# A change to a kernel

A Trainium2 kernel in Tile. Each change is traced through the code before it is run; then its result is given, and at the end why.

## The inputs

From the reference program:

~~~python
D_MODEL = 2048
BATCH = 1
SEQ = 256
DEPTH = 1
P_DIM = 256
EPS = 1e-6
NEG = -1e30
BRANCH_WIDTH = 2048
N_BRANCH = 3
A_INNER = BRANCH_WIDTH
A_HEAD_DIM = 64
A_HEADS = A_INNER // A_HEAD_DIM
A_GROUPS = 8
A_STATE = 128
A_CONV = 4
A_CONV_CH = A_INNER + 2 * A_GROUPS * A_STATE
A_CHUNK = 128
B_HEADS = 16
B_KV_HEADS = 4
B_HEAD_DIM = BRANCH_WIDTH // B_HEADS
B_KV_DIM = B_KV_HEADS * B_HEAD_DIM
CMP_LEN = 32
CMP_STRIDE = 16
CMP_HIDDEN = 256
SEL_LEN = 64
SEL_TOPK = 16
SEL_LOCAL = 2
WINDOW = 512
Q_BLOCK = 128
C_HEADS = 8
C_HEAD_DIM = BRANCH_WIDTH // C_HEADS
C_CHUNK = 128
ROPE_BASE = 10000.0
IN_SIZES = (
    A_INNER, A_INNER, A_GROUPS * A_STATE, A_GROUPS * A_STATE, A_HEADS,
    BRANCH_WIDTH, B_KV_DIM, B_KV_DIM, B_KV_DIM, B_KV_DIM, B_KV_DIM, B_KV_DIM, 3 * B_HEADS, BRANCH_WIDTH,
    BRANCH_WIDTH, BRANCH_WIDTH, BRANCH_WIDTH, BRANCH_WIDTH,
    N_BRANCH * D_MODEL,
)
IN_DIM = sum(IN_SIZES)
kernel_name = 'hybrid_ssd_nsa_retention_block'
~~~

The reference program's inputs, by name, type and shape:

~~~text
x: float32 [1, 256, 2048]
p: float32 [1, 1, 256, 256]
norm_pre: float32 [1, 2048]
norm_post: float32 [1, 2048]
w_in: float32 [1, 2048, 27728]
conv_w: float32 [1, 4, 4096]
conv_b: float32 [1, 4096]
dt_bias: float32 [1, 32]
a_log: float32 [1, 32]
d_skip: float32 [1, 32]
ssm_norm: float32 [1, 2048]
cmp_pe: float32 [1, 2, 32, 128]
cmp_w1: float32 [1, 2, 4096, 256]
cmp_w2: float32 [1, 2, 256, 128]
ret_norm: float32 [1, 2048]
w_branch: float32 [1, 3, 2048, 2048]
w_out: float32 [1, 2048, 2048]
ple_proj: float32 [1, 256, 2048]
ple_gate: float32 [1, 2048, 2048]
ple_norm: float32 [1, 2048]
~~~

## The kernel

This version passes the check below. Parts that the changes do not touch are left out, as marked.

~~~python
from contextlib import ExitStack
import numpy as np
import concourse.bass as bass
import concourse.tile as tile
from concourse import mybir
F32 = mybir.dt.float32
F32R = mybir.dt.float32r
AF = mybir.ActivationFunctionType
ALU = mybir.AluOpType
AX = mybir.AxisListType
P = 128
D = 2048
KT = D // P
T = 256
EPS = 1e-6
NEG = -1e30
CH = 512
OFF = dict(xa=0, za=2048, ba=4096, ca=5120, dta=6144, q=6176, kc=8224, vc=8736, ks=9248, vs=9760,
           kw=10272, vw=10784, gb=11296, zb=11344, qc=13392, kcc=15440, vcc=17488, zc=19536, gm=21584)
def plan():
    s = []
    def add(kind, n):
        s.extend(((kind, n), j) for j in range(4))
    def mix(a, b):
        for j in range(4):
            s.append((a, j))
            s.append((b, j))
    for kind, cnt in (("ba", 2), ("ca", 2), ("xa", 4), ("za", 4)):
        for n in range(cnt):
            add(kind, n)
            if kind == "ba" and n == 0:
                s.append((("sm", 0), 0))
    for n in range(4):
        add("gmA", n)
        add("wA", n)
    add("kc", 0)
    add("vc", 0)
    mix(("ks", 0), ("cmp", 0))
    mix(("vs", 0), ("cmp", 1))
    add("kw", 0)
    add("vw", 0)
    for n in range(4):
        add("q", n)
        add("zb", n)
    for n in range(4):
        add("gmB", n)
        add("wB", n)
    for n in range(4):
        add("qc", n)
        add("kcc", n)
        add("vcc", n)
    for n in range(4):
        add("zc", n)
    for n in range(4):
        add("gmC", n)
    for n in range(4):
        add("wC", n)
    for n in range(4):
        add("wo", n)
    s.append((("pp", 0), 0))
    s.append((("pp", 0), 1))
    for n in range(4):
        add("pg", n)
    return s
POOL = {(("pp", 0), 1), (("pg", 0), 0), (("pg", 0), 1)}
class K:
    pass
DEBUG = False
def build(ctx, tc, I, out, HB=4, WARM=10):
    nc = tc.nc
    ST = plan()
    SM = ST.index((("sm", 0), 0))
    PC = [p for p in ST if p != (("sm", 0), 0)]
    const = ctx.enter_context(tc.tile_pool(name="const", bufs=1))
    big = ctx.enter_context(tc.tile_pool(name="big", bufs=1))
    stream = ctx.enter_context(tc.tile_pool(name="stream", bufs=1))
    work = ctx.enter_context(tc.tile_pool(name="work", bufs=1))
    psum = ctx.enter_context(tc.tile_pool(name="psum", bufs=1, space=bass.MemoryType.PSUM))
    ctx.enter_context(tc.manual_schedule())
    _n = [0]
    def nm(x):
        _n[0] += 1
        return f"{x}_{_n[0]}"
    def W(tag, shape, bufs=2, dt=F32):
        return work.tile(shape, dt, name=nm(tag), tag=tag, bufs=bufs)
    def BIG(tag, shape, dt=F32):
        return big.tile(shape, dt, name=nm(tag), tag=tag, bufs=1)
    def PS(tag, shape, bufs):
        return psum.tile(shape, F32, name=nm(tag), tag=tag, bufs=bufs)
    def mmbank():
        return PS("mm", [P, CH], 3)
    def tpbank(shape):
        return PS("tp", shape, 2)
    def bgbank(shape):
        return PS("bg", shape, 3)
    mm = nc.tensor.matmul
    def mm1(o, lhsT, rhs):
        mm(o, lhsT, rhs, start=True, stop=True)
    def cp(o, i, **kw):
        nc.scalar.activation(o, i, AF.Copy, **kw)
    def tt(o, a_, b_, op, eng=None):
        (eng or nc.vector).tensor_tensor(out=o, in0=a_, in1=b_, op=op)
    def bcm(ap, n):
        return ap.unsqueeze(1).to_broadcast([ap.shape[0], n, ap.shape[1]])
    def bcl(ap, n):
        return ap.unsqueeze(2).to_broadcast([ap.shape[0], ap.shape[1], n])
    cst = const.tile([P, I["cst"].shape[1]], F32, name="cst")
    vec = const.tile([P, I["vec"].shape[1]], F32, name="vec")
    npre = const.tile([P, KT], F32, name="npre")
    nc.scalar.dma_start(npre, I["npre"])
    def views(t_, table):
        r = K()
        o = 0
        for n, shp in table:
            w = int(np.prod(shp))
            ap = t_[:, o:o + w]
            if len(shp) == 2:
                ap = ap.rearrange("p (a b) -> p a b", a=shp[0])
            setattr(r, n, ap)
            o += w
        return r
    CP = views(cst, CST)
    V = views(vec, VEC)
    ident = CP.ident
    mhalf = const.tile([P, 1], F32, name="mhalf")
    nc.vector.memset(mhalf, -0.5)
    ones = const.tile([P, 1], F32, name="ones")
    nc.vector.memset(ones, 1.0)
    def rsqrt(dst, src, n):
        w = src.shape[-1]
        t = W("rs", [P, w], 2)
        nc.vector.tensor_scalar(t, src, 1.0 / n, EPS, ALU.mult, ALU.add)
        tt(dst, t, mhalf.to_broadcast([P, w]), ALU.pow, nc.gpsimd)
    def tr(dst, src, k=P):
        nc.tensor.transpose(dst, src, ident[0:k, 0:k])
    raw, hi_, lo_ = {}, {}, {}
    NH = 2 * len(PC)
    def load(s):
        raw[s] = stream.tile([P, 4 * CH], F32, name=nm("raw"), tag="raw", bufs=3)
        if s >= 4:
            nc.sync.dma_start(raw[s], I["wst"][s])
            return
        step = 1 if s == 0 else 2
        for k in range(0, 4, step):
            kk = slice(4 * s + k, 4 * s + k + step)
            nc.sync.dma_start(xtr[:, kk, :], I["xT"][:, kk, :])
            nc.sync.dma_start(raw[s][:, k * CH:(k + step) * CH], I["wst"][s][:, k * CH:(k + step) * CH])
    def split_hi(h):
        hi_[h] = stream.tile([P, 2 * CH], F32R, name=nm("hi"), tag="hi", bufs=HB)
        cp(hi_[h], raw[h // 2][:, (h % 2) * 2 * CH:(h % 2 + 1) * 2 * CH])
    def split_lo(h):
        lo_[h] = stream.tile([P, 2 * CH], F32R, name=nm("lo"), tag="lo", bufs=HB)
        tt(lo_[h], raw[h // 2][:, (h % 2) * 2 * CH:(h % 2 + 1) * 2 * CH], hi_[h].bitcast(F32), ALU.subtract,
           nc.gpsimd if PC[h // 2] in POOL and h % 2 else None)
    xh = BIG("xh", [P, KT, T], F32R)
    xl = BIG("xl", [P, KT, T], F32R)
    xtr = BIG("yh", [P, KT, T])
    xsq = BIG("yl", [P, KT, T])
    ssq = BIG("y", [P, 2, T])
    wz = W("u1", [P, CH], 2, mybir.dt.bfloat16)
    nc.vector.memset(wz, 0.0)
    wps = bgbank([P, CH])
    for i in range(WARM):
        mm(wps, wz[:, 0:P], wz, start=True, stop=True)
    def first_split(h):
        hi_[h] = stream.tile([P, 2 * CH], F32R, name=nm("hi"), tag="hi", bufs=HB)
        lo_[h] = stream.tile([P, 2 * CH], F32R, name=nm("lo"), tag="lo", bufs=HB)
        for k in range(2):
            kk = 2 * h + k
            cp(xh[:, kk, :], xtr[:, kk, :], scale=npre[:, kk:kk + 1])
            nc.vector.scalar_tensor_tensor(xl[:, kk, :], xtr[:, kk, :], npre[:, kk:kk + 1], xh[:, kk, :].bitcast(F32),
                                           ALU.mult, ALU.subtract)
            r = raw[h // 2][:, ((h % 2) * 2 + k) * CH:((h % 2) * 2 + k + 1) * CH]
            sl = slice(k * CH, (k + 1) * CH)
            cp(hi_[h][:, sl], r)
            tt(lo_[h][:, sl], r, hi_[h][:, sl].bitcast(F32), ALU.subtract)
    rstd = const.tile([P, 2], F32, name="rstd")
    rsc = const.tile([P, 2], F32, name="rsc")
    qsc = const.tile([P, 2, 8], F32, name="qsc")
    ksc = const.tile([P, 2, 8], F32, name="ksc")
    strir = const.tile([P, P], F32R, name="strir")
    rk = [rstd[:, t:t + 1] for t in range(2)]
    def square(h):
        nc.scalar.activation(xsq[:, 2 * h:2 * h + 2, :], xtr[:, 2 * h:2 * h + 2, :], AF.Square)
        if h:
            tt(ssq, xsq[:, 0:2, :] if h == 1 else ssq, xsq[:, 2 * h:2 * h + 2, :], ALU.add, nc.gpsimd)
    def g_stats():
        ps = bgbank([P, 2])
        for t in range(2):
            for i in range(2):
                mm(ps[:, t:t + 1], ssq[:, i, t * P:(t + 1) * P], ones, start=i == 0, stop=i == 1)
        yield
        rsqrt(rstd, ps, D)
        nc.vector.tensor_scalar_mul(rsc, rstd, 128.0 ** -0.5)
        for t in range(2):
            nc.vector.tensor_scalar_mul(qsc[:, t, :], CP.xi[:, t, :], rk[t])
            nc.vector.tensor_scalar_mul(ksc[:, t, :], CP.gneg[:, t, :], rk[t])
        cp(strir, CP.stri)
    sg = const.tile([P, 2, 48], F32, name="sg")
    dt = const.tile([P, 2, 32], F32, name="dt")
    a = const.tile([P, 2, 32], F32, name="a")
    ahl = const.tile([P, 2, 2, 32], F32R, name="ahl")
    dend = const.tile([P, 32], F32, name="dend")
    eacs = const.tile([P, 32], F32, name="eacs")
    S = K()
    S.ev = {}
    done = set()
    def sm_load():
        S.wsr = stream.tile([P, KT, 80], F32, name="wsr", tag="raw", bufs=3)
        nc.sync.dma_start(S.wsr, I["ws"])
    def sm_split():
        S.ws = BIG("mg", [P, 2, KT, 80], F32R)
        cp(S.ws[:, 0], S.wsr)
        tt(S.ws[:, 1], S.wsr, S.ws[:, 0].bitcast(F32), ALU.subtract)
    def sm_mm():
        S.smp = mmbank()
        for k in range(KT):
            for i, (x_, w_) in enumerate(((xh, 0), (xh, 1), (xl, 0))):
                mm(S.smp[0:80, 0:T], S.ws[:, w_, k, :], x_[:, k, :], start=(k == 0 and i == 0),
                   stop=(k == KT - 1 and i == 2))
    def g_small():
        yield
        sT = W("u1", [80, T], 2)
        cp(sT, S.smp[0:80, 0:T])
        yield
        pst = tpbank([P, 2, 80])
        for t in range(2):
            tr(pst[:, t, :], sT[:, t * P:(t + 1) * P], 80)
        yield
        v = W("dtv", [P, 2, 32], 1)
        for t in range(2):
            nc.vector.scalar_tensor_tensor(v[:, t, :], pst[:, t, 0:32], rk[t], V.dtb, ALU.mult, ALU.add)
            nc.scalar.activation(sg[:, t, :], pst[:, t, 32:80], AF.Sigmoid, scale=rk[t])
        e = W("dte", [P, 2, 32], 1)
        nc.vector.scalar_tensor_tensor(e, v, -1.0, v, ALU.mult, ALU.min)
        nc.scalar.activation(e, e, AF.Exp)
        ea = W("dta", [P, 32], 1)
        nc.scalar.activation(ea, V.alog, AF.Exp)
        z = W("dtz", [P, 2, 32], 1)
        nc.vector.tensor_scalar_add(z, e, 2.0)
        nc.vector.reciprocal(z, z)
        nc.vector.tensor_mul(z, z, e)
        w2 = W("dtw", [P, 2, 32], 1)
        nc.vector.tensor_mul(w2, z, z)
        pl = W("dtp", [P, 2, 32], 1)
        nc.vector.tensor_scalar_mul(pl, w2, 1.0 / 17.0)
        for c in (15, 13, 11, 9, 7, 5, 3):
            nc.vector.scalar_tensor_tensor(pl, pl, 1.0 / c, w2, ALU.add, ALU.mult)
        nc.vector.scalar_tensor_tensor(pl, pl, 1.0, z, ALU.add, ALU.mult)
        nc.vector.tensor_scalar_max(v, v, 0.0)
        nc.vector.scalar_tensor_tensor(dt, pl, 2.0, v, ALU.mult, ALU.add)
        for t in range(2):
            nc.vector.scalar_tensor_tensor(a[:, t, :], ea, -1.0, dt[:, t, :], ALU.mult, ALU.mult)
        cp(ahl[:, 0], a)
        tt(ahl[:, 1], a, ahl[:, 0].bitcast(F32), ALU.subtract)
        for _ in range(5):
            yield
        ps = bgbank([P, 2, 32])
        mm1(ps[:, 0, :], CP.stri, a[:, 0, :])
        mm1(ps[:, 1, :], CP.tri, a[:, 1, :])
        yield
        nc.scalar.activation(dend, ps[:, 0, :], AF.Exp)
        nc.scalar.activation(eacs, ps[:, 1, :], AF.Exp)
    def evac_raw(ps, scale):
        r = W("ev", [P, CH], 4)
        cp(r, ps, scale=scale)
        return r
    def to_T(rows, pair):
        tp = tpbank([P, 2, T])
        for jj in range(2):
            for t in range(2):
                c0 = (2 * pair + jj) * P
                tr(tp[:, jj, t * P:(t + 1) * P], rows[t][:, c0:c0 + P])
        return tp
    def evs(kind, n):
        return [S.ev[kind, n, t] for t in range(2)]
    def conv_ct(cv, tp, ct, jj):
        nc.scalar.activation(cv[:, jj, :], tp[:, jj, :], AF.Identity, scale=V.cw[:, ct, 3:4], bias=V.cb[:, ct:ct + 1])
        for j in (2, 1, 0):
            sh = 3 - j
            nc.vector.scalar_tensor_tensor(cv[:, jj, sh:], tp[:, jj, :T - sh], V.cw[:, ct, j:j + 1], cv[:, jj, sh:],
                                           ALU.mult, ALU.add)
    def g_ba(n):
        if n == 0:
            S.BC = BIG("yl", [P, 16, T])
            S.misc = BIG("mg", [P, 2, D])
            S.y = BIG("y", [P, 2, D])
            S.Bn = S.misc[:, 1, 0:1024].rearrange("p (g n) -> p g n", g=8)
        rows = evs("ba", n)
        yield from conv4(rows, 16 + 4 * n, S.BC[:, 4 * n:4 * n + 4, :])
        tp = tpbank([P, 4, P])
        for g in range(4):
            tr(tp[:, g, :], S.BC[:, 4 * n + g, 0:P])
        yield
        cp(S.Bn[:, 4 * n:4 * n + 4, :], tp)
    def conv4(rows, ct0, dest):
        for pr in range(2):
            tp = to_T(rows, pr)
            yield
            cv = W("u1", [P, 2, T], 2)
            for jj in range(2):
                conv_ct(cv, tp, ct0 + 2 * pr + jj, jj)
            if pr == 1:
                yield
                yield
            nc.scalar.activation(dest[:, 2 * pr:2 * pr + 2, :], cv, AF.Silu)
            yield
        yield
        yield
    def g_ca(n):
        rows = evs("ca", n)
        yield from conv4(rows, 24 + 4 * n, S.BC[:, 8 + 4 * n:12 + 4 * n, :])
        S.CB = S.misc[:, 0, :].rearrange("p (c g l) -> p c g l", c=2, g=8)
        for c in range(2):
            csl = slice(c * P, (c + 1) * P)
            ps = bgbank([P, 4, P])
            for g in range(4):
                mm1(ps[:, g, :], S.BC[:, 4 * n + g, csl], S.BC[:, 8 + 4 * n + g, csl])
            yield
            tt(S.CB[:, c, 4 * n:4 * n + 4, :], ps, bcm(CP.tri, 4), ALU.mult)
            if c == 0:
                yield
    def g_xa(n):
        rows = evs("xa", n)
        hsl = slice(8 * n, 8 * n + 8)
        ysl = slice(n * CH, (n + 1) * CH)
        yv = [S.y[:, c, ysl] for c in range(2)]
        yvh = [v.rearrange("p (h d) -> p h d", h=8) for v in yv]
        xs = [W("u2", [P, 2, T], 2) for _ in range(2)]
        asg = {}
        Ms = {}
        def prep(c, gi):
            if gi == 0:
                asg[c, gi] = [W("u4", [P, 4, P], 2, F32R) for _ in range(2)]
            else:
                g_ = W("gate", [P, 2, 4, P], 1, F32R)
                asg[c, gi] = [g_[:, 0], g_[:, 1]]
            g4 = 4 * (2 * n + gi)
            for i in range(2):
                tt(asg[c, gi][i], bcl(ahl[:, i, c, g4:g4 + 4].bitcast(F32), P), bcm(CP.tri, 4), ALU.mult, nc.gpsimd)
        def seg(c, gi):
            p_ = bgbank([P, 4, P])
            for i in range(2):
                mm(p_, strir, asg[c, gi][i], start=i == 0, stop=i == 1)
            return p_
        def decay(c, gi, p_):
            M = Ms[c, gi] = W("u5", [P, 4, P], 2)
            nc.scalar.activation(M, p_, AF.Exp)
            tt(M, M, bcm(S.CB[:, c, 2 * n + gi, :], 4), ALU.mult)
        def ydiag(c):
            yd = bgbank([P, CH])
            for gi in range(2):
                for h in range(4):
                    hh = gi * 4 + h
                    mm1(yd[:, hh * 64:(hh + 1) * 64], Ms[c, gi][:, h, :], xdt[c][:, hh, :])
            return yd
        def back(c):
            tp = tpbank([P, CH])
            for j in range(4):
                tr(tp[:, j * P:(j + 1) * P], xs[j // 2][:, j % 2, c * P:(c + 1) * P])
            return tp.rearrange("p (h d) -> p h d", h=8)
        def back_post(c, tph):
            xd = W("u3", [P, 8, 64], 4)
            tt(xd, tph, bcl(dt[:, c, hsl], 64), ALU.mult)
            tt(yvh[c], tph, bcl(V.dsk[:, hsl], 64), ALU.mult)
            return xd
        for pr in range(2):
            tp = to_T(rows, pr)
            yield
            if pr == 1:
                nc.scalar.activation(xs[0], cv, AF.Silu)
            cv = W("u1", [P, 2, T], 2)
# ... lines 373 to 416 left out
        tt(yv[1], yv[1], tmp.rearrange("p h d -> p (h d)"), ALU.add, nc.gpsimd)
        done.add(("xa", n))
    def ev_z(ps, kind, n, t):
        assert (("xa", n) if kind == "za" else ("vcc", n)) in done
        sz = W("ev", [P, CH], 4)
        nc.scalar.activation(sz, ps, AF.Silu, scale=rk[t])
        ysl = S.y[:, t, n * CH:(n + 1) * CH]
        tt(ysl, ysl, sz, ALU.mult)
    def put_T(tp, hi, lo, ct, gain):
        if gain is None:
            cp(hi[:, ct:ct + 2, :], tp)
            tt(lo[:, ct:ct + 2, :], tp, hi[:, ct:ct + 2, :].bitcast(F32), ALU.subtract)
            return
        for jj in range(2):
            c = ct + jj
            cp(hi[:, c, :], tp[:, jj, :], scale=gain[:, c:c + 1])
            nc.vector.scalar_tensor_tensor(lo[:, c, :], tp[:, jj, :], gain[:, c:c + 1], hi[:, c, :].bitcast(F32),
                                           ALU.mult, ALU.subtract)
    def y_tiles():
        S.yh = BIG("yh", [P, KT, T], F32R)
        S.yl = BIG("yl", [P, KT, T], F32R)
    def g_z(kind, n, gain):
        if n == 0:
# ... lines 440 to 442 left out
        for pr in range(2):
            tp = to_T([S.y[:, t, n * CH:(n + 1) * CH] for t in range(2)], pr)
            yield
            put_T(tp, S.yh, S.yl, 4 * n + 2 * pr, gain)
            if kind == "za":
                jk = W("u6", [P, CH], 2)
# ... lines 449 to 451 left out
        if kind == "za" and n == 3:
            s2 = W("s2", [P, 2], 1)
            nc.vector.tensor_reduce(s2, S.ssA, AX.X, ALU.add)
            S.rA = const.tile([P, 2], F32, name="rA")
            rsqrt(S.rA, s2, D)
    def g_k(kind):
        rows = evs(kind, 0)
        if kind == "ks":
            S.k2 = BIG("yh", [P, 2, 4, 2, T], F32R)
        b = 0 if kind == "ks" else 1
        for pr in range(2):
            tp = to_T(rows, pr)
# ... lines 464 to 469 left out
    def g_cmpin(i):
        rows = evs("kc" if i == 0 else "vc", 0)
        kcT = W("gate", [P, 4, T], 1)
        for pr in range(2):
# ... lines 474 to 477 left out
        if i == 0:
            S.blk = [BIG("yl", [P, 32, 120], F32R), None]
            S.w2 = W("u2", [P, 2, 2, P], 2)
            nc.sync.dma_start(S.w2, I["w2"])
            S.sid = W("u2", [P, P], 2)
            nc.sync.dma_start(S.sid, I["sid"])
        else:
            S.blk[1] = BIG("y", [P, 32, 120], F32R)
        bl = S.blk[i]
        prev = None
        for l0 in (0, 8, 16, 24, None):
            yield
            cur = None
            if l0 is not None:
                bf = W("u1", [P, 8, 4, 15], 2)
                m, lo = divmod(l0, 16)
                src = kcT.rearrange("p g (j l) -> p g l j", l=16)[:, :, lo:lo + 8, m:m + 15]
                for g in range(4):
                    tt(bf[:, :, g, :], src[:, g], bcl(V.pe[:, i, l0:l0 + 8], 15), ALU.add, nc.gpsimd)
# ... lines 497 to 502 left out
            yield
        done.add(("cmpin", i))
    def cmp_mm(i, j, h):
        assert ("cmpin", i) in done
        if j == 0 and h == 0:
            S.cacc = bgbank([P, CH])
        H = 2 * PC.index((("cmp", i), j)) + h
        for l4 in range(4):
            l = 8 * j + 4 * h + l4
            for q, w_ in enumerate((hi_[H], lo_[H])):
                mm(S.cacc[0:120, 0:256], S.blk[i][:, l, :], w_[:, l4 * 256:(l4 + 1) * 256],
                   start=(l == 0 and q == 0), stop=(l == 31 and q == 1))
    def g_cmpout(i):
        ps = S.cacc
# ... lines 517 to 544 left out
        S.vc2 = W("vc2", [48, 4, P], 1, F32R)
        cp(S.vc2, op[0:48])
        tt(S.vc2[32:48], op[32:48], S.vc2[32:48].bitcast(F32), ALU.subtract)
    def g_q(g):
# ... lines 549 to 552 left out
        if g == 0:
            S.y = BIG("y", [P, 16, T])
        prs = {}
        pcs = {}
        sgs = [sg[:, t, :].rearrange("p (h b) -> p h b", b=3) for t in range(2)]
        def q_post(pr, tp):
            sl = slice(2 * pr, 2 * pr + 2)
            cp(qh[:, sl, :], tp)
            nc.vector.tensor_copy(qT[pr], tp)
            tt(ql[pr], tp, qh[:, sl, :].bitcast(F32), ALU.subtract)
        def cmp_scores(t):
            sc = bgbank([P, 4, 16])
            for r in range(4):
                mm1(sc[:, r, :], qT[r // 2][:, r % 2, t * P:(t + 1) * P], S.kc2[:, g * 32:g * 32 + 16])
            return sc
        def cmp_soft1(t, sc):
            ss = W("ss", [P, 4, 16], 2)
            tt(ss, sc, bcm(CP.cadd[:, t, :], 4), ALU.add)
            mx = W("mx", [P, 4], 2)
            nc.vector.tensor_reduce(mx, ss, AX.X, ALU.max)
            tt(ss, ss, bcl(mx, 16), ALU.subtract)
            nc.scalar.activation(ss, ss, AF.Exp)
            return ss
        def cmp_soft2(t, ss):
            sm = W("sm", [P, 4], 2)
            nc.vector.tensor_reduce(sm, ss, AX.X, ALU.add)
            nc.vector.reciprocal(sm, sm)
            tt(sm, sm, sgs[t][:, 4 * g:4 * g + 4, 0], ALU.mult)
            tt(ss, ss, bcm(CP.cmul[:, t, :], 4), ALU.mult)
            pc = W("pc", [P, 4, 48], 1)
            tt(pc[:, :, 0:16], ss, bcl(sm, 16), ALU.mult)
            pch = W("pch", [P, 4, 16], 1, F32R)
            cp(pch, pc[:, :, 0:16])
# ... lines 586 to 589 left out
        def cmp_T(pc):
            tpc = tpbank([48, 4, P])
            for r in range(4):
                tr(tpc[:, r, :], pc[:, r, :])
            return tpc
        def cmp_Tpost(t, tpc):
            pcs[t] = W("u5", [48, 4, P], 2, F32R)
            cp(pcs[t], tpc)
        def scores(t, r):
            nk = (t + 1) * P
            s2 = bgbank([P, 2, nk])
            q1, q2 = qh[:, r, t * P:(t + 1) * P], ql[r // 2][:, r % 2, t * P:(t + 1) * P]
            for i, (q_, j) in enumerate(((q1, 0), (q1, 1), (q2, 0))):
                mm(s2, q_, S.k2[:, j, g, :, 0:nk], start=i == 0, stop=i == 2)
            return s2
# ... lines 605 to 617 left out
        def soft2(t, r):
            pr_, sm2 = prs[t, r]
            nc.vector.reciprocal(sm2, sm2)
            tt(sm2, sm2, sgs[t][:, 4 * g + r, 1:3], ALU.mult)
            for b in range(2):
                nc.vector.tensor_scalar_mul(pr_[:, b, :], pr_[:, b, :], sm2[:, b:b + 1])
        def pT(t, b, kt):
            tp = tpbank([P, 4, P])
            for r in range(4):
                tr(tp[:, r, :], prs[t, r][0][:, b, kt * P:(kt + 1) * P])
            return tp
        def pT_post(tp):
            ph = W("u1", [P, 4, P], 2, F32R)
            pl = W("u2", [P, 4, P], 2, F32R)
            cp(ph, tp)
            tt(pl, tp, ph.bitcast(F32), ALU.subtract)
            return ph, pl
        def o_mm(ob, b, kt, p2, start):
            for i, (a_, b_) in enumerate(((0, 0), (0, 1), (1, 0))):
                mm(ob, S.v2[:, a_, b, kt, g * P:(g + 1) * P], p2[b_], start=start and i == 0, stop=False)
        def o_end(t, ob):
            mm(ob, S.vc2[:, g, :], pcs[t], start=False, stop=True)
        def o_evac(t, ob):
            cp(S.y[:, 4 * g:4 * g + 4, t * P:(t + 1) * P], ob)
# ... lines 642 to 723 left out
    def g_zb(n):
# ... lines 725 to 733 left out
        y_tiles()
        for c in range(0, KT, 2):
            cp(S.yh[:, c:c + 2, :], S.y[:, c:c + 2, :])
            tt(S.yl[:, c:c + 2, :], S.y[:, c:c + 2, :], S.yh[:, c:c + 2, :].bitcast(F32), ALU.subtract)
            if c == 6:
                yield
                yield
    def ev_rot(ps, kind, n, t):
        tab = qsc if kind == "qc" else ksc
        rot = W("u3", [P, 2, 2, P], 4)
        t1 = W("u1", [P, 2, 2, P], 2)
# ... lines 745 to 753 left out
    def g_vcc(n):
        if n == 0:
            S.y = BIG("y", [P, 2, D])
        for h in range(2):
            hd = 2 * n + h
# ... lines 759 to 768 left out
            for c in range(2):
                for d in range(2):
                    mm(sp[:, 0:2, :] if c == 0 else sp[:, 2, :], kT[:, d, c * P:(c + 1) * P], qT[:, d, c * P:],
                       start=d == 0, stop=d == 1)
            yield
# ... lines 774 to 795 left out
            if h == 0:
                yield
        done.add(("vcc", n))
    def ev_w(ps, br, n, t):
        sl = slice(n * CH, (n + 1) * CH)
        g = S.gate[n][:, t, :]
        if br == "A":
            if n == 0 and t == 0:
                S.mg = BIG("mg", [P, 2, D])
            nc.vector.scalar_tensor_tensor(S.mg[:, t, sl], ps, S.rA[:, t:t + 1], g, ALU.mult, ALU.mult)
        else:
            tmp = W("u6", [P, CH], 2)
            tt(tmp, ps, g, ALU.mult)
            tt(S.mg[:, t, sl], S.mg[:, t, sl], tmp, ALU.add, nc.gpsimd)
    def ev_gm(ps, br, n, t):
        if t == 0:
            if n == 0:
                S.gate = {}
            if br == "C":
                if n == 0:
                    S.gC = BIG("y", [P, 2, D])
                S.gate[n] = S.gC[:, :, n * CH:(n + 1) * CH]
            else:
                S.gate[n] = W("gate", [P, 2, CH], 1)
        nc.scalar.activation(S.gate[n][:, t, :], ps, AF.Sigmoid, scale=rk[t])
    def g_wC(n):
        if n == 0:
            S.mh = BIG("xh", [P, KT, T], F32R)
            S.ml = BIG("xl", [P, KT, T], F32R)
        yield
        yield
        for pr in range(2):
            tp = to_T([S.mg[:, t, n * CH:(n + 1) * CH] for t in range(2)], pr)
            yield
            put_T(tp, S.mh, S.ml, 4 * n + 2 * pr, None)
            if pr == 0:
                yield
        done.add(("mT", n))
    def wo_begin():
        S.x1 = BIG("mg", [P, 2, D])
        S.xr = BIG("y", [P, 2, D])
        for t in range(2):
            nc.sync.dma_start(S.xr[:, t, :], I["xn"][t])
        S.gn = []
# ... lines 840 to 842 left out
        S.pT = W("u1", [P, 2, T], 2)
        nc.sync.dma_start(S.pT, I["pT"])
        S.ph = W("u4", [P, 2, T], 2, F32R)
        S.pl = W("u4", [P, 2, T], 2, F32R)
# ... lines 847 to 850 left out
    def p_split():
        cp(S.ph, S.pT)
        tt(S.pl, S.pT, S.ph.bitcast(F32), ALU.subtract)
    def ev_wo(ps, n, t):
# ... lines 855 to 857 left out
        tt(S.x1[:, t, sl], ps, S.gn[n], ALU.mult)
        if n == 1 and t == 0:
            p_split()
        if n == 3:
# ... lines 862 to 866 left out
    def tot(ss, t, dst):
        s = W("tot", [P, 1], 2)
        nc.vector.tensor_reduce(s, ss[:, t, :], AX.X, ALU.add)
        rsqrt(dst[:, t:t + 1], s, D)
    def x1_sum(t, n):
        sl = slice(n * CH, (n + 1) * CH)
        nc.vector.scalar_tensor_tensor(S.x1[:, t, sl], S.x1[:, t, sl], S.r1[:, t:t + 1], S.xr[:, t, sl],
                                       ALU.mult, ALU.add)
    def x1_T(t, n):
        tp = tpbank([P, 4, P])
        for j in range(4):
            tr(tp[:, j, :], S.x1[:, t, n * CH + j * P:n * CH + (j + 1) * P])
        return tp
    def x1_put(t, n, tp):
        hv = S.x1h[:, 4 * n:4 * n + 4, t * P:(t + 1) * P]
        cp(hv, tp)
        tt(S.x1l[:, 4 * n:4 * n + 4, t * P:(t + 1) * P], tp, hv.bitcast(F32), ALU.subtract)
    def x1_sq(t):
        for n in range(4):
            jk = W("u6", [P, CH], 2)
            nc.scalar.activation(jk, S.x1[:, t, n * CH:(n + 1) * CH], AF.Square, accum_out=S.ss2[:, t, n:n + 1])
        tot(S.ss2, t, S.r2)
    def g_fin():
        S.x1h = BIG("yh", [P, KT, T], F32R)
        S.x1l = BIG("yl", [P, KT, T], F32R)
        for _ in range(6):
            yield
# ... lines 894 to 900 left out
            if t == 0:
                yield
                yield
        yield
        x1_sq(0)
        yield
        yield
        x1_sq(1)
    def pp_begin():
        S.e = BIG("xh", [P, 2, D])
        S.pn = BIG("xl", [P, D])
        nc.sync.dma_start(S.pn, I["plen"])
    def ev_pp(ps, u):
        n, t = divmod(u, 2)
        cp(S.e[:, t, n * CH:(n + 1) * CH], ps)
    def pp_mm(u):
        n, t = divmod(u, 2)
        H = 2 * PC.index((("pp", 0), 0)) + n
        ps = mmbank()
        tsl = slice(t * P, (t + 1) * P)
        for k in range(2):
            sl = slice(k * CH, (k + 1) * CH)
            for i, (x_, w_) in enumerate(((S.ph, hi_), (S.ph, lo_), (S.pl, hi_))):
                mm(ps, x_[:, k, tsl], w_[H][:, sl], start=(k == 0 and i == 0), stop=(k == 1 and i == 2))
        return ps
    def ev_pg(ps, n, t):
        sl = slice(n * CH, (n + 1) * CH)
        g = W("ev", [P, CH], 4)
        nc.scalar.activation(g, ps, AF.Sigmoid, scale=S.r2[:, t:t + 1])
        tt(g, g, S.e[:, t, sl], ALU.mult)
        jk = W("u6", [P, CH], 2)
        nc.scalar.activation(jk, g, AF.Square, accum_out=S.ss3[:, t, n:n + 1])
        tt(S.e[:, t, sl], g, S.pn[:, sl], ALU.mult)
        if n == 3:
            tot(S.ss3, t, S.r3)
            for m in range(4):
                ms = slice(m * CH, (m + 1) * CH)
                nc.vector.scalar_tensor_tensor(S.e[:, t, ms], S.e[:, t, ms], S.r3[:, t:t + 1], S.x1[:, t, ms],
                                               ALU.mult, ALU.add)
                nc.sync.dma_start(out[t * P:(t + 1) * P, ms], S.e[:, t, ms])
    def evac(ch, ps, t):
        kind, n = ch
        if kind in ("ba", "ca", "xa", "kc", "vc", "ks", "kw", "vcc"):
            S.ev[kind, n, t] = evac_raw(ps, rk[t])
        elif kind == "q":
            S.ev[kind, n, t] = evac_raw(ps, rsc[:, t:t + 1])
        elif kind in ("vs", "vw"):
            if kind == "vs" and t == 0:
                S.v2 = BIG("yl", [P, 2, 2, 2, CH], F32R)
            b = 0 if kind == "vs" else 1
            hi = S.v2[:, 0, b, t, :]
            cp(hi, ps, scale=rk[t])
            nc.vector.scalar_tensor_tensor(S.v2[:, 1, b, t, :], ps, rk[t], hi.bitcast(F32), ALU.mult, ALU.subtract)
        elif kind in ("qc", "kcc"):
            S.ev[kind, n, t] = ev_rot(ps, kind, n, t)
        elif kind == "zb":
            S.ev[kind, n, t] = W("ev", [P, CH], 4)
            nc.scalar.activation(S.ev[kind, n, t], ps, AF.Silu, scale=rk[t])
        elif kind in ("za", "zc"):
            ev_z(ps, kind, n, t)
        elif kind[:2] == "gm":
            ev_gm(ps, kind[2], n, t)
        elif kind in ("wA", "wB", "wC"):
            ev_w(ps, kind[1], n, t)
        elif kind == "wo":
            ev_wo(ps, n, t)
        elif kind == "pg":
            ev_pg(ps, n, t)
    def after(ch):
        kind, n = ch
        f = {"ba": lambda: g_ba(n), "ca": lambda: g_ca(n), "xa": lambda: g_xa(n), "za": lambda: g_z("za", n, V.ssm),
             "kc": lambda: g_cmpin(0), "vc": lambda: g_cmpin(1), "ks": lambda: g_k("ks"), "kw": lambda: g_k("kw"),
             "q": lambda: g_q(n), "zb": lambda: g_zb(n), "vcc": lambda: g_vcc(n),
             "zc": lambda: g_z("zc", n, V.ret), "wC": lambda: g_wC(n)}.get(kind)
        if f:
            queue.append(f())
    def lhs(kind):
        if kind in ("wA", "wB", "wC"):
            return S.yh, S.yl
        if kind == "wo":
            return S.mh, S.ml
        if kind == "pg":
            return S.x1h, S.x1l
        return xh, xl
    queue = []
    def step(g):
        try:
            next(g)
            return True
        except StopIteration:
            queue.remove(g)
            return False
    def drain():
        if queue and DEBUG:
            print("drained", [q_.__name__ for q_ in queue])
        while queue:
            step(queue[0])
    acc = {}
    slots = []
    i = 0
    while i < len(ST):
        ch, j = ST[i]
        if ch[0] == "sm":
            slots.append(("sm",))
            i += 1
        elif ch[0] == "cmp":
            for h in range(2):
                slots.append(("cmp", ch[1], j, h))
            i += 1
        elif ch[0] == "pp":
            slots.extend(("pp", 4 * j + u) for u in range(4))
            i += 1
        elif ch in (("wo", 3), ("pg", 3)) and j == 2 or ch == ("pg", 0) and j == 0:
            for t in range(2):
                for d in range(2):
                    slots.append(("mm", ch, [(j + d, h, t) for h in range(2)]))
            i += 2
        elif j == 3:
            for t in range(2):
                slots.append(("mm", ch, [(j, h, t) for h in range(2)]))
            i += 1
        else:
            for h in range(2):
                slots.append(("mm", ch, [(j, h, t) for t in range(2)]))
            i += 1
    def halves(sl):
        if sl[0] == "sm":
            return []
        if sl[0] == "cmp":
            return [2 * PC.index((("cmp", sl[1]), sl[2])) + sl[3]]
        if sl[0] == "pp":
            return [2 * PC.index((("pp", 0), 0)) + sl[1] // 2]
        return [2 * PC.index((sl[1], j)) + h for j, h, t in sl[2]]
    uses = [halves(sl) for sl in slots]
    last_use = {}
    for i, u in enumerate(uses):
        for h in u:
            last_use[h] = i
    def products(ch, j, h, t):
        H_, L_ = lhs(ch[0])
        if j == 0 and h == 0:
            acc[ch, t] = mmbank()
        ps = acc[ch, t]
        tsl = slice(t * P, (t + 1) * P)
        hh = 2 * PC.index((ch, j)) + h
        for k in range(2):
            wh, wl = (w[hh][:, k * CH:(k + 1) * CH] for w in (hi_, lo_))
            kk = 4 * j + 2 * h + k
            mm(ps, H_[:, kk, tsl], wh, start=(kk == 0), stop=False)
            mm(ps, H_[:, kk, tsl], wl, start=False, stop=False)
            mm(ps, L_[:, kk, tsl], wh, start=False, stop=(kk == KT - 1))
    nxt = K()
    nxt.load, nxt.hi, nxt.lo = 0, 0, 0
    for s in range(3):
        load(s)
        nxt.load += 1
    def ahead(i, need):
        cur = max([h for u in uses[:i + 1] for h in u], default=-1)
        while nxt.load < len(PC):
            s = nxt.load
            if s == 4 and nxt.lo >= 4 and "sm" not in done:
                sm_load()
                nc.sync.dma_start(cst, I["cst"])
                nc.sync.dma_start(vec, I["vec"])
                done.add("sm")
            if nxt.lo < 2 * (s - 1 if s in (4, 5) else s - 2) or s == 6 and "sm split" not in done:
                break
            load(s)
            nxt.load += 1
        if need is not None:
            top_hi = top_lo = need
        else:
            top_hi, top_lo = cur + 3, cur + 2
        while nxt.hi < NH and nxt.hi <= top_hi and nxt.hi // 2 < nxt.load:
            h = nxt.hi
            if h < 8:
                if h > top_lo:
                    break
                first_split(h)
                nxt.lo = h + 1
            else:
                if need is None and last_use[h - HB] > i:
                    break
                split_hi(h)
            nxt.hi += 1
        while nxt.lo < nxt.hi and nxt.lo <= top_lo:
            split_lo(nxt.lo)
            nxt.lo += 1
    evq = []
    def flush():
        while evq:
            e = evq.pop(0)
            if e[0] == "pp":
                ev_pp(e[1], e[2])
                continue
            ch, t = e
            evac(ch, acc.pop((ch, t)), t)
            if t == 1:
                after(ch)
    for i, sl in enumerate(slots):
        if uses[i]:
            ahead(i - 1, max(uses[i]))
        if sl[0] == "mm" and sl[1] in (("wA", 0), ("wB", 0), ("wC", 0)) and sl[2][0][:2] == (0, 0):
            drain()
        if sl[0] == "mm" and sl[1] == ("wo", 0):
            if sl[2][0][:2] == (0, 0):
                wo_begin()
            if sl[2][0][0] == 3:
                assert ("mT", 3) in done
        st = None
        if i == 7:
            st = g_stats()
            next(st)
        g = None
        while queue and g is None:
            g = queue[0]
            if not step(g):
                g = None
        if sl[0] == "mm":
            for j, h, t in sl[2]:
                products(sl[1], j, h, t)
        elif sl[0] == "cmp":
            cmp_mm(*sl[1:])
        elif sl[0] == "sm":
            sm_mm()
        elif sl[0] == "pp":
            if sl[1] == 0:
                pp_begin()
            pps = pp_mm(sl[1])
        if st:
            next(st, None)
        flush()
        if g:
            step(g)
        if sl[0] == "sm":
            queue.append(g_small())
        if sl[0] == "cmp" and sl[2] == 3 and sl[3] == 1:
            queue.append(g_cmpout(sl[1]))
        if sl[0] == "pp":
            evq.append(("pp", pps, sl[1]))
        if sl[0] == "mm":
            for j, h, t in sl[2]:
                if j == 3 and h == 1:
                    evq.append((sl[1], t))
        ahead(i, None)
        if i < 7:
            square(i)
            if i == 6:
                square(7)
                sm_split()
                done.add("sm split")
    drain()
    flush()
CST = [("ident", (P,)), ("tri", (P,)), ("stri", (P,)), ("cos", (2, P)), ("sin", (2, P)),
       ("causal", (P,)), ("cadd", (2, 16)), ("cmul", (2, 16)), ("xi", (2, 8)), ("gneg", (2, 8))]
VEC = [("ssm", (16,)), ("ret", (16,)), ("cw", (32, 4)), ("cb", (32,)), ("dtb", (32,)), ("alog", (32,)),
       ("dsk", (32,)), ("pe", (2, 32))]
_lg = np.log1p(-np.exp2(-5.0 - np.arange(8)))
def constants():
    i = np.arange(P)
    c = {}
    c["ident"] = np.eye(P)
    c["tri"] = i[:, None] <= i[None, :]
    c["stri"] = i[:, None] > i[None, :]
    inv = np.float32(10000.0) ** (-np.arange(0, 256, 2, dtype=np.float32) / np.float32(256))
    pos = np.arange(T, dtype=np.float32)
    ang = (pos[:, None] * inv[None, :]).astype(np.float32)
    c["cos"] = np.cos(ang).reshape(2, P, P).transpose(1, 0, 2)
    c["sin"] = np.sin(ang).reshape(2, P, P).transpose(1, 0, 2)
    tt = np.arange(T).reshape(2, P).T
    c["causal"] = np.where(i[None, :] <= i[:, None], 0.0, NEG)
    n = np.arange(16)
    ok = (n * 16 + 31)[None, None, :] <= tt[:, :, None]
    c["cadd"] = np.where(ok, 0.0, NEG)
    c["cmul"] = ok
    c["xi"] = np.exp(_lg * (tt[:, :, None] + 1.0))
    c["gneg"] = np.exp(-_lg * (tt[:, :, None] + 1.0)) / 16.0
    return np.ascontiguousarray(
        np.concatenate([np.asarray(c[k], np.float64).reshape(P, -1) for k, _ in CST], 1).astype(np.float32))
def stacked_identity():
    sid = np.zeros((P, P))
    for g in range(4):
        for n in range(15):
            sid[g * 15 + n, g * 32 + n] = sid[60 + g * 15 + n, g * 32 + n] = 1
    return sid.astype(np.float32)
def layout(inputs):
    f = {k: np.asarray(v) for k, v in inputs.items()}
    w_in = f["w_in"][0]
    def cols(x):
        return x.reshape(-1, P).T
    def rep(x):
        return np.broadcast_to(x[None, :], (P, x.shape[0]))
    def block(w):
        return w.reshape(4, 4, P, CH).transpose(0, 2, 1, 3).reshape(4, P, 4 * CH)
    def chunk(kind, n):
        sl = slice(n * CH, (n + 1) * CH)
        if kind[:2] == "gm":
            o = OFF["gm"] + D * "ABC".index(kind[2]) + n * CH
            return w_in[:, o:o + CH]
        if kind in ("wA", "wB", "wC"):
            return f["w_branch"][0, "ABC".index(kind[1])][:, sl]
        if kind == "wo":
            return f["w_out"][0][:, sl]
        if kind == "pg":
            return f["ple_gate"][0][:, sl]
        o = OFF[kind] + n * CH
        w = w_in[:, o:o + CH]
        if kind in ("qc", "kcc"):
            w = w.reshape(D, 2, P, 2).transpose(0, 1, 3, 2).reshape(D, CH)
        return w
    ST = plan()
    ST.remove((("sm", 0), 0))
    wst = np.empty((len(ST), P, 4 * CH), np.float32)
    cache = {}
    for s, (ch, j) in enumerate(ST):
        if ch[0] == "cmp":
            w = f["cmp_w1"][0, ch[1]].reshape(4, 8, P, 256)[j]
            wst[s] = w.transpose(1, 0, 2).reshape(P, 2048)
        elif ch[0] == "pp":
            w = f["ple_proj"][0][:, j * 1024:(j + 1) * 1024].reshape(2, P, 2, CH)
            wst[s] = w.transpose(1, 2, 0, 3).reshape(P, 2048)
        else:
            if ch not in cache:
                cache[ch] = block(chunk(*ch))
            wst[s] = cache[ch][j]
    ws = np.concatenate([w_in[:, OFF["dta"]:OFF["dta"] + 32], w_in[:, OFF["gb"]:OFF["gb"] + 48]], 1)
    v = {"ssm": cols(f["ssm_norm"][0]), "ret": cols(f["ret_norm"][0]),
         "cw": f["conv_w"][0].reshape(4, 32, P).transpose(2, 1, 0), "cb": cols(f["conv_b"][0]),
         "dtb": rep(f["dt_bias"][0]), "alog": rep(f["a_log"][0]), "dsk": rep(f["d_skip"][0]),
         "pe": f["cmp_pe"][0].transpose(2, 0, 1)}
    x = f["x"][0]
    return {
        "wst": wst,
        "ws": np.ascontiguousarray(ws.reshape(KT, P, 80).transpose(1, 0, 2)),
        "xT": np.ascontiguousarray(x.T.reshape(KT, P, T).transpose(1, 0, 2)),
        "xn": np.ascontiguousarray(x.reshape(2, P, D)),
        "pT": np.ascontiguousarray(f["p"][0, 0].T.reshape(2, P, T).transpose(1, 0, 2)),
        "npost": np.ascontiguousarray(rep(f["norm_post"][0])),
        "plen": np.ascontiguousarray(rep(f["ple_norm"][0])),
        "w2": np.ascontiguousarray(f["cmp_w2"][0].reshape(2, 2, P, P).transpose(2, 0, 1, 3)),
        "sid": stacked_identity(),
        "npre": np.ascontiguousarray(cols(f["norm_pre"][0])),
        "vec": np.ascontiguousarray(np.concatenate([v[k].reshape(P, -1) for k, _ in VEC], 1)),
        "cst": constants(),
    }
def kernel(**inputs):
    import concourse.bacc as bacc
    from concourse.bass_utils import run_bass_kernel_spmd
    arrays = layout(inputs)
    nc = bacc.Bacc("TRN2", target_bir_lowering=False, num_devices=1)
    I = {n: nc.dram_tensor(n, a.shape, mybir.dt.from_np(a.dtype), kind="ExternalInput").ap() for n, a in arrays.items()}
    out = nc.dram_tensor("out_0_dram", (T, D), F32, kind="ExternalOutput").ap()
    with tile.TileContext(nc, schedule_with_timeline_sim=True) as tc:
        with ExitStack() as ctx:
            build(ctx, tc, I, out)
    r = run_bass_kernel_spmd(nc, [arrays], core_ids=[0])
    return r.results[0]["out_0_dram"].reshape(1, T, D)
~~~

## The check

Each version is built for the chip and then run in the instruction-level simulator with its race detector on. The run must end, and the outputs must be finite and agree with the reference within bounds. A version can fail by a data race, a semaphore race, a deadlock, NaN or inf, wrong values, a read of memory that it has not written, or a refusal by the build. The simulator fills memory that was never written with NaN and refuses most reads of bytes that still belong to an earlier tile. Tile gives a tile its slot at its first write; tiles of one tag take their slots in the order in which the code first writes them, while other ready work may be reordered; a deadlock over slots is found when the kernel is built. The race detector takes semaphore waits and drains, with what follows from them, as order. Queue order serves between TensorE's matmuls and transposes, except in the row-tile case below; on another engine it does not order a compute instruction's write after an earlier compute instruction's read, whatever the distance. It also counts as data races, when nothing orders them, two engines on one PSUM bank and 32-partition quadrant, reads included; two matmuls from different row tiles of one tiling mode into one bank and quadrant; and two Pool instructions in which different Q7 cores both read or both write the same 16 partitions, the cores being counted from each operand's start partition. A wait on an engine's compute instruction covers its earlier compute instructions. Most reads of SBUF or PSUM bytes last written under another tensor's name are refused, padding included.

## Change 1, to the kernel above

~~~diff
--- before.py
+++ after.py
@@ -28,7 +28,7 @@
     for kind, cnt in (("ba", 2), ("ca", 2), ("xa", 4), ("za", 4)):
         for n in range(cnt):
             add(kind, n)
-            if kind == "ba" and n == 0:
+            if kind == "ba" and n == 1:
                 s.append((("sm", 0), 0))
     for n in range(4):
         add("gmA", n)
@@ -1058,15 +1058,16 @@
         cur = max([h for u in uses[:i + 1] for h in u], default=-1)
         while nxt.load < len(PC):
             s = nxt.load
-            if s == 4 and nxt.lo >= 4 and "sm" not in done:
-                sm_load()
+            if s == 4 and "cst" not in done:
                 nc.sync.dma_start(cst, I["cst"])
                 nc.sync.dma_start(vec, I["vec"])
-                done.add("sm")
-            if nxt.lo < 2 * (s - 1 if s in (4, 5) else s - 2) or s == 6 and "sm split" not in done:
+                done.add("cst")
+            if nxt.lo < 2 * (s - 1 if s in (SM - 1, SM) else s - 2) or s == SM + 1 and "sm split" not in done:
                 break
             load(s)
             nxt.load += 1
+            if s == SM - 2:
+                sm_load()
         if need is not None:
             top_hi = top_lo = need
         else:
@@ -1087,6 +1088,7 @@
             split_lo(nxt.lo)
             nxt.lo += 1
     evq = []
+    SLSM = slots.index(("sm",))
     def flush():
         while evq:
             e = evq.pop(0)
@@ -1130,6 +1132,14 @@
         if st:
             next(st, None)
         flush()
+        if i < 7:
+            square(i)
+        if i == 6:
+            square(7)
+        ahead(i, None)
+        if i == SLSM - 2:
+            sm_split()
+            done.add("sm split")
         if g:
             step(g)
         if sl[0] == "sm":
@@ -1142,13 +1152,6 @@
             for j, h, t in sl[2]:
                 if j == 3 and h == 1:
                     evq.append((sl[1], t))
-        ahead(i, None)
-        if i < 7:
-            square(i)
-            if i == 6:
-                square(7)
-                sm_split()
-                done.add("sm split")
     drain()
     flush()
 CST = [("ident", (P,)), ("tri", (P,)), ("stri", (P,)), ("cos", (2, P)), ("sin", (2, P)),
~~~

### Trace

**Step 1. Hunks in order.**
- `plan`: the `sm` entry follows `ba` 1 instead of `ba` 0. `SM` goes from 4 to 8; `PC` is unchanged.
- `ahead`: `cst` and `vec` are loaded at `s == 4`. The load gates move to `s in (SM - 1, SM)` = (7, 8) and `s == SM + 1` = 9. `sm_load()` runs after `load(6)`. This touches tag `raw` (3 slots) and the sync queue.
- `SLSM = slots.index(("sm",))`: an index.
- Main loop, added: `square(i)`, `square(7)`, `ahead(i, None)` and `sm_split()` now stand between `flush()` and `step(g)`. `sm_split` runs at `i == SLSM - 2`. This touches `xsq` ("yl"), `ssq` ("y") and `S.ws` ("mg", one slot).
- Main loop, removed: the old tail, with `sm_split` at `i == 6`.

**Step 2. Slot numbers.** A chunk gives two slots for each of j = 0, 1, 2 and two for j = 3, which is 8. So `ba` 0 holds slots 0 to 7, `ba` 1 holds 8 to 15, and `("sm",)` is slot 16. `SLSM` is 16 and `sm_split` runs at i = 14. Formerly `sm` was slot 8 and the split ran at i = 6.

**Step 3. Raw slots by hand.** Does `wsr` get a slot? Three loads come first.
- i = 0: `ahead(-1, 0)` makes lo 1; `ahead(0, None)` makes lo 3.
- i = 1: `load(3)` since 3 >= 2; at s = 4 `cst` and `vec` are issued, then 3 < 4 breaks; later lo is 4.
- i = 2: `load(4)`; lo 5.
- i = 3: lo 6.
- i = 4: `load(5)`; lo 7.
- i = 5: lo 8, and `split_hi(8)` is issued, as `last_use[4]` is 4.
- i = 6: `load(6)` since 8 >= 8, then `sm_load()`.

Write order in the tag is raw 0 to 6, `wsr`, raw 7, and so on. `wsr` is eighth, so it follows raw 4. The splits of halves 8 and 9 are not all in the code yet at that point. Can that close a cycle? Those splits need raw 4, whose DMA is ahead on the sync queue, and `hi`/`lo` buffers last used at slots 4 and 5. Neither depends on a later sync DMA. The `wsr` DMA waits until raw 4 is released, and that release can come. Raw 7 follows raw 5 with lo >= 12, raw 8 follows raw 6 with lo >= 14, and raw 9 follows `wsr` after `"sm split"`. No cycle here.

**Step 4. Moved squares.** Does `square(i)` now read unloaded `xtr`? `square(6)` and `square(7)` read rows 12 to 15, which `load(3)` fetches at i = 1. `g_stats` reads `ssq` at i = 7, after `square(7)` at i = 6. The next tile of "yl", `S.BC`, is first written later, in `g_ba(0)`. The move leaves writer and readers in the same order.

**Step 5. `cst` and `vec`.** The DMAs are emitted at i = 1. The first printed readers are `g_stats` (`CP.xi`, i = 7) and the transposes of `g_ba`. `S.ws` no longer precedes them, but neither reader needs it. This closes.

**Step 6. Tag "mg", one slot.** Two tiles meet: `S.ws = BIG("mg", [P, 2, KT, 80], F32R)` in `sm_split`, and `S.misc = BIG("mg", [P, 2, D])` in `g_ba(0)`. A tile takes its slot at its first write. Which one is written first now?

The first write of `S.misc` is `cp(S.Bn[:, 4 * n:4 * n + 4, :], tp)`, the end of `g_ba(0)`. When is that reached? Slot 7 appends `(("ba", 0), 1)` to `evq`. `flush()` at i = 8 evacuates it and `after` appends `g_ba(0)`. At i = 8 the variable `g` was already settled as None, so the first step comes at i = 9. Each trip then steps it twice, before and after the products.

- i = 9: step 1, `to_T`, first yield; step 2, convolution and Silu for pr = 0, yield.
- i = 10: step 3, `to_T` for pr = 1; step 4, convolution, then the first of the two extra yields.
- i = 11: step 5, the second extra yield; step 6, Silu, yield.
- i = 12: steps 7 and 8, the two yields after the loop.
- i = 13: step 9, four transposes into `tp`, yield; step 10, `cp(S.Bn[...], tp)`, and the generator ends.

So `S.misc` is first written at i = 13 and `S.ws` at i = 14. In the code before the change, the split at i = 6 preceded `g_ba(0)`, so `S.ws` was first and `sm_mm` at slot 8 released it.

**Step 7. Can `S.ws` still get its slot?** It must wait until every access of `S.misc` has finished. Those accesses include `g_ba(1)`'s write of `S.Bn`, the `tt(S.CB[...])` of `g_ca`, and the read in `decay`: `tt(M, M, bcm(S.CB[:, c, 2 * n + gi, :], 4), ALU.mult)`. In `decay`, `M` is `Exp` of `p_`, and `seg` makes `p_` from `asg`, which `prep` builds from `ahl`. `ahl` is written only in `g_small`, from `a`, which comes from `sT`, a copy of `S.smp`. `S.smp` is the product of `sm_mm`, which reads `S.ws`.

The cycle is therefore one of data: `S.ws` waits for the release of `S.misc`, which waits for `decay`, which waits for `ahl`, which waits for `sm_mm`, which waits for `S.ws`. Reordering other ready work cannot break it. In addition, `cp(S.ws[:, 0], S.wsr)` stands on ScalarE, whose instructions `tc.manual_schedule()` keeps in the order written, so later Silu and split work stands behind it.

**Step 8. Check of the count.** Could `sm_split` come before step 10 after all? Placing it ahead of `step(g)` helps only within one trip, and the trips differ: 13 against 14. `queue` holds nothing before `g_ba(0)`, since `g_stats` is stepped separately and `g_small` is queued only after slot 16. No generator delays it. The part of `g_xa` left out is not needed: `prep`, `seg` and `decay` are printed, and their calls must lie in the gap, since `Ms` feeds `ydiag`.

**Step 9. Remaining places.** `g_small` now follows slot 16, and its results `dt` and `ahl` are needed first by `g_xa`, queued after the `xa` chunks, so the later place alone would be in time. `mmbank` has three slots; at slot 16 the two `ba` 1 accumulators and `S.smp` fill them, as `ba` 0's did before.

**Step 10. Weighing.** The early `wsr` request only waits. The inverted first writes of "mg" close a cycle on every schedule, and the slot search at build time should meet it before any simulation. The expected result is a deadlock over the "mg" slot.

Verdict before the run: it deadlocks (chance of passing: 4 in 100).

### Result

The version deadlocked.

~~~text
DeadlockException: Deadlock detected!
Tile mg_69_523 (needed by I-524, InstActivation from kernel.py::100) is waiting for a slot of tag 'mg' of pool 'big' (bufs=1); all of that tag's slots are held by mg_47_383.
Tile raw_72_530 (needed by I-531, InstDMACopy from kernel.py::141) is waiting for a slot of tag 'raw' of pool 'stream' (bufs=3); all of that tag's slots are held by raw_70_526, raw_71_528, wsr_308.
If the tiles on a line above must be live at the same time, raise bufs= for their tag or give some of them another tag.
  line 1256, in kernel: with tile.TileContext(nc, schedule_with_timeline_sim=True) as tc:
~~~

## Trying a fix

Steps 6 and 7 found it: `mg_69_523` is `S.ws`, wanted by its `cp` I-524 at i = 14, and holder `mg_47_383` is `S.misc`, written at i = 13. Second line: load `raw_72_530` is blocked because `wsr_308` awaits that split. Running `sm_split` at i = 13, before `step(g)`, restores the order.

~~~diff
--- before.py
+++ after.py
@@ -1138,5 +1138,5 @@
             square(7)
         ahead(i, None)
-        if i == SLSM - 2:
+        if i == SLSM - 3:
             sm_split()
             done.add("sm split")
~~~

At i = 13 `sm_split` precedes step 10, so `S.ws` takes "mg" first and `sm_mm` releases it. The new risk is `cp(S.Bn)` waiting on ScalarE until slot 16. `ahead(13, None)` has already emitted `hi` up to 16 and `lo` up to 15, so slots 14 and 15, which use halves 14 and 15, and `sm_mm` need nothing behind it. The raw loads wait only for splits. A later hidden fault remains possible. Chance of passing: 86 in 100.

The patched version passed the check.

The run confirms that splitting at i = 13 ends the wait; the patched version was not run on a chip. The patch cures the fault and keeps the later `sm` slot and the moved tail. It gives up one trip of the later split, and `cp(S.Bn[...], tp)` now waits on ScalarE for `sm_mm` at slot 16, with later copies behind it. The change's remaining hunks passed only together, so none is proven alone.

## Why change 1 failed

The deciding rule, a slot taken at first write, is a stated rule of the check. Under it the only slot of a tag is freed after all accesses of its holder, and a holder whose last reads need the waiting tile's product can never be freed. The passing kernel used the same two tiles and was protected by splitting at i = 6, before `S.misc` was written.

On a chip. The build stops while the instructions are being ordered, so no program exists and nothing reaches a chip.

The trace in hindsight. Steps 6 and 7 decided it, and the passing run of the patched version, which moves only the split, bears out the count of 13 against 14.

Step 3's "raw 9 follows `wsr`" is false: the `s == SM + 1` gate lets raw 9 be loaded only after `sm_split`, so `raw_70_526`, `raw_71_528` and `raw_72_530`, numbered just after `mg_69_523`, are raw 9, 10 and 11. Raw 9 and raw 10 took slots while `wsr` kept its own, and raw 11 is the one that waits, since the splits of raw 9 and raw 10 also stand behind `cp(S.ws[:, 0], S.wsr)` on ScalarE. No cycle starts there.

Step 8 rested on left-out lines for the calls of `prep`, `seg` and `decay` in `g_xa`; the printed definitions and the message support it.

To carry over. When a change moves a first write in a tag with few slots, recount the order of the tag's first writes, generator steps included, and see whether all its slots can be held by tiles whose release depends on a tile that still waits for one.
